# A change to a kernel

A Trainium2 kernel in Tile for eight cores. Each change is traced through the code before it is run; then its result is given, and at the end why.

## The inputs

From the reference program:

~~~python
D_MODEL = 1024
BATCH = 1
SEQ = 256
DEPTH = 1
HEAD_DIM = 64
N_HEADS_SB = 8
N_HEADS_MOBA = 8
D_SB = N_HEADS_SB * HEAD_DIM
D_MOBA = N_HEADS_MOBA * HEAD_DIM
SB_Q_BLOCK = 128
MOBA_BLOCK = 256
MOBA_TOPK = 3
MOBA_Q_CHUNK = 16
REL_BUCKETS = 32
REL_MAX_DIST = 128
N_EXPERTS = 32
TOP_K = 4
D_EXPERT = D_MODEL
SWIGLU_LIMIT = 7.0
SWIGLU_ALPHA = 1.702
RMS_EPS = 1e-6
IN_SPLIT_POINTS = (D_SB, 2 * D_SB, 3 * D_SB, 3 * D_SB + D_MOBA, 3 * D_SB + 2 * D_MOBA, 3 * D_SB + 3 * D_MOBA, 3 * D_SB + 3 * D_MOBA + D_MODEL)
D_IN_PROJ = 3 * D_SB + 3 * D_MOBA + 2 * D_MODEL
kernel_name = "hybrid_stickbreak_moba_moe_block"
_gather_blocks = jax.vmap(jax.vmap(lambda blk, idx: blk[idx]))
_drawn_inputs = setup_float32
def setup_float32(seed: int = 0) -> dict:
    key = jax.random.key(0)
    ks = jax.random.split(key, 15)
    f32 = jnp.float32
    nrm = lambda k, shape, s: jax.random.normal(k, shape, f32) * s
    return {
        "x": nrm(ks[0], (BATCH, SEQ, D_MODEL), 1.0),
        "norm_mix_g": 1.0 + nrm(ks[1], (DEPTH, D_MODEL), 0.02),
        "w_in": nrm(ks[2], (DEPTH, D_MODEL, D_IN_PROJ), D_MODEL ** -0.5),
        "w_proj_sb": nrm(ks[3], (DEPTH, D_SB, D_MODEL), D_SB ** -0.5),
        "w_proj_moba": nrm(ks[4], (DEPTH, D_MOBA, D_MODEL), D_MOBA ** -0.5),
        "w_out": nrm(ks[5], (DEPTH, D_MODEL, D_MODEL), D_MODEL ** -0.5),
        "rel_bias": nrm(ks[6], (REL_BUCKETS, N_HEADS_MOBA), 0.5),
        "norm_ffn_g": 1.0 + nrm(ks[7], (DEPTH, D_MODEL), 0.02),
        "w_router": nrm(ks[8], (DEPTH, D_MODEL, N_EXPERTS), D_MODEL ** -0.5),
        "b_router": nrm(ks[9], (DEPTH, N_EXPERTS), 0.01),
        "w_gate_up": nrm(ks[10], (DEPTH, N_EXPERTS, D_MODEL, 2 * D_EXPERT), D_MODEL ** -0.5),
        "b_gate_up": nrm(ks[11], (DEPTH, N_EXPERTS, 2 * D_EXPERT), 0.02),
        "w_down": nrm(ks[12], (DEPTH, N_EXPERTS, D_EXPERT, D_MODEL), D_EXPERT ** -0.5),
        "b_down": nrm(ks[13], (DEPTH, N_EXPERTS, D_MODEL), 0.02),
        "norm_final_g": 1.0 + nrm(ks[14], (D_MODEL,), 0.02),
    }
def setup_float32(seed=0):
    import zlib
    import numpy as np
    out = dict(_drawn_inputs(seed))
    spreads = {}
    factors = {'b_gate_up': 5.383, 'b_down': 6.134, 'norm_final_g': 2.876}
    for name, (base, spread) in spreads.items():
        noise = np.random.default_rng([zlib.crc32(name.encode()), seed]).standard_normal(out[name].shape)
        drawn = base * np.exp(spread * noise) if base else spread * noise
        out[name] = __import__('jax').numpy.asarray(drawn.astype(out[name].dtype))
    for name, factor in factors.items():
        out[name] = (out[name] * factor).astype(out[name].dtype)
    return out
def setup_inputs():
    return {k: jnp.asarray(v).astype(jnp.bfloat16) for k, v in setup_float32(0).items()}
~~~

## The kernel

This version passes the check below. Parts that the changes do not touch are left out, as marked.

~~~python
import math
import numpy as np
import ml_dtypes
import concourse.bass as bass
from concourse import mybir
from concourse.kernels.custom_comms.mesh import tile_mesh_einops_device
BF = mybir.dt.bfloat16
F32 = mybir.dt.float32
I32 = mybir.dt.int32
A = mybir.AluOpType
AF = mybir.ActivationFunctionType
AX = mybir.AxisListType
G8 = [list(range(8))]
C8 = ("core_a", "core_b", "hbm")
NEG = -1.0e30
NW = 32
CAP = 64
DEPTH = 3
HPT = BF
def input_shard_spec():
    return {
        "w_gate_up": (None, C8, None, None),
        "b_gate_up": (None, C8, None),
        "w_down": (None, C8, None, None),
        "b_down": (None, C8, None),
        "w_proj_sb": (None, None, C8),
        "w_proj_moba": (None, None, C8),
        "w_out": (None, C8, None),
        "rel_bias": (None, C8),
    }
def _buckets():
    n = np.arange(256)
    nf = np.maximum(n, 1).astype(np.float32)
    large = 16 + (np.log(nf / np.float32(16)) / np.float32(math.log(8)) * np.float32(16)).astype(np.int32)
    large = np.minimum(large, 31)
    return np.where(n < 16, n, large)
def _consts():
    i = np.arange(128)
    ident = np.eye(128, dtype=np.float32)
    iota = np.broadcast_to(np.arange(1, CAP + 1, dtype=np.float32)[None, :], (128, CAP))
    m = np.arange(32)
    rsum = np.concatenate([((i[:, None] % 16) * 2 + a == m[None, :]) for a in range(2)], axis=1).astype(np.float32)
    cb = np.concatenate([ident, iota, rsum], axis=1).astype(ml_dtypes.bfloat16)
    oh = np.zeros((33, 384), np.float32)
    b = _buckets()
    for j in range(256):
        oh[b[255 - j], j] = 1.0
    oh[32, 256:] = NEG
    return cb, oh.astype(ml_dtypes.bfloat16)
def overflow(tc, ps, sb, ins, big, hall, gov, bgu, sel, ident, ovt, acc0):
    nc = tc.nc
    hT = sb.tile([128, 8, 256], BF, name="o_hT", tag="B4")
    acc = [sb.tile([128, 1024], F32, name="o_acc", tag=t) for t in ("C4", "F4")]
    ge = sb.tile([128, 2], F32, name="o_ge")
    w = big[:, 2048:4096].rearrange("p (k g c) -> p k g c", k=8, g=2)
    wd = big[:, 4096:5120]
    for a in range(2):
        nc.vector.memset(acc[a][:], 0.0)
    for k in range(8):
        t = ps.tile([128, 256], BF, name="o_t", tag="hpu", bufs=2)
        for a in range(2):
            nc.tensor.transpose(t[:, a * 128:(a + 1) * 128], hall[:, a, k * 128:(k + 1) * 128], ident)
        nc.vector.tensor_copy(hT[:, k, :], t[:])
    gu = ins["w_gate_up"][0].rearrange("e (k p) c -> p e k c", p=128)
    dn = ins["w_down"][0]
    def add(y):
        for a in range(2):
            for u in range(2):
                o = acc[a][:, u * 512:(u + 1) * 512]
                nc.vector.scalar_tensor_tensor(out=o, in0=y[2 * a + u][:], scalar=ge[:, a:a + 1], in1=o, op0=A.mult, op1=A.add)
    def ytiles():
        return [ps.tile([128, 512], F32, name="o_y", tag=t, bufs=n) for t, n in (("y20", 1), ("y21", 1), ("hpu", 2), ("hpu", 2))]
    with tc.For_i(0, 4) as e:
        rows = sb.tile([128, 128], BF, name="o_r", tag="tb")
        nc.vector.tensor_copy(ge[:], gov[:, :, bass.ds(e, 1)].rearrange("p a e -> p (a e)"))
        nc.vector.tensor_copy(rows[:], sel[:, bass.ds(e, 1), :].rearrange("p e c -> p (e c)"))
        with tc.For_i(0, 8) as f:
            for g in range(2):
                nc.scalar.dma_start(out=w[:, :, g, :], in_=gu[:, bass.ds(e, 1), :, bass.ds(f * 128 + g * 1024, 128)].rearrange("p e k c -> p (e k) c"))
            nc.scalar.dma_start(out=wd, in_=dn[bass.ds(e, 1), bass.ds(f * 128, 128), :].rearrange("e p c -> (e p) c"))
            bg = sb.tile([128, 2, 128], BF, name="o_bg", tag="toep")
            for g in range(2):
                nc.vector.tensor_copy(bg[:, g, :], bgu[:, bass.ds(f * 128 + g * 1024, 128)])
            p = ps.tile([128, 2, 256], F32, name="o_p", tag="hpg", bufs=2)
            for g in range(2):
                nc.tensor.matmul(p[:, g, :], lhsT=bg[:, g, :], rhs=rows[:].unsqueeze(1).broadcast_to([128, 2, 128]), start=g == 0, stop=False, skip_group_check=True)
                for k in range(8):
                    nc.tensor.matmul(p[:, g, :], lhsT=w[:, k, g, :], rhs=hT[:, k, :], start=False, stop=k == 7, skip_group_check=True)
            g5 = sb.tile([128, 256], F32, name="o_g", tag="E2")
            uu = sb.tile([128, 256], F32, name="o_u", tag="uu")
            th = sb.tile([128, 256], F32, name="o_h", tag="th")
            ac = sb.tile([128, 256], BF, name="o_a", tag="qT")
            nc.vector.tensor_scalar(out=g5[:], in0=p[:, 0, :], scalar1=7.0, scalar2=0.5, op0=A.min, op1=A.mult)
            nc.scalar.activation(th[:], g5[:], AF.Tanh, scale=1.702)
            nc.vector.tensor_scalar(out=uu[:], in0=p[:, 1, :], scalar1=7.0, scalar2=-7.0, op0=A.min, op1=A.max)
            nc.vector.scalar_tensor_tensor(out=uu[:], in0=uu[:], scalar=1.0, in1=g5[:], op0=A.add, op1=A.mult)
            nc.vector.scalar_tensor_tensor(out=ac[:], in0=th[:], scalar=1.0, in1=uu[:], op0=A.add, op1=A.mult)
            y = ytiles()
            for a in range(2):
                for u in range(2):
                    nc.tensor.matmul(y[2 * a + u][:], lhsT=ac[:, a * 128:(a + 1) * 128], rhs=wd[:, u * 512:(u + 1) * 512], start=True, stop=True)
            add(y)
    for a in range(2):
        nc.vector.tensor_copy(ovt[:, a, :], acc[a][:])
        nc.tensor.matmul(acc0[a][:], lhsT=ident, rhs=ovt[:, a, 0:512], start=False, stop=False, skip_group_check=True)
def kernel(tc, ins, outs):
    nc = tc.nc
    out = outs[0]
    cb_np, oh_np = _consts()
    cb_d = nc.inline_tensor(cb_np, name="cb_const")
    oh_d = nc.inline_tensor(oh_np, name="oh_const")
    pid = nc.partition_id()
    w_in = ins["w_in"]
    x = ins["x"]
    with tc.sbuf_pool(name="wpool", bufs=NW) as wpool, tc.sbuf_pool(name="main", bufs=1) as sb:
        xs = sb.tile([128, 2, 1024], BF, name="xs", tag="A4")
        wi = sb.tile([128, 8, 640], BF, name="wi", tag="D10")
        cb = sb.tile([128, 256], BF, name="cb")
        grm = sb.tile([8, 128], BF, name="grm")
        grf = sb.tile([8, 128], BF, name="grf")
        gm = sb.tile([128, 8], F32, name="gm")
        gf = sb.tile([128, 8], F32, name="gf")
        rb = sb.tile([33, 1], BF, name="rb")
        oh = sb.tile([33, 384], BF, name="oh")
        wv = w_in[0].rearrange("(k p) c -> p k c", p=128)
        def wi_load(eng, src, dst, n=64):
            eng.dma_start(out=wi[:, :, dst:dst + n], in_=wv[:, :, bass.ds(pid * n + src, n)])
        nc.vector.memset(rb[:], 1.0)
        nc.sync.dma_start(out=xs[:, 0, :], in_=x[0, 0:128, :])
        nc.scalar.dma_start(out=cb[:], in_=cb_d[:, :])
        nc.gpsimd.dma_start(out=grm[:], in_=ins["norm_mix_g"][0].rearrange("(k p) -> k p", p=128))
        nc.sync.dma_start(out=xs[:, 1, :], in_=x[0, 128:256, :])
        nc.gpsimd.dma_start(out=rb[0:32, :], in_=ins["rel_bias"][:, :])
        nc.gpsimd.dma_start(out=oh[:], in_=oh_d[:, :])
        wp = sb.tile([128, 2, 4, 128], BF, name="wp", tag="wp2")
        nc.scalar.dma_start(out=wp[:, 0], in_=ins["w_proj_sb"][0].rearrange("(p j) c -> p j c", j=4))
        wi_load(nc.sync, 0, 0)
        wi_load(nc.sync, 1536, 64)
        wi_load(nc.sync, 512, 128)
        wi_load(nc.sync, 2048, 192)
        wi_load(nc.sync, 1024, 256)
        wi_load(nc.sync, 2560, 320)
        wi_load(nc.sync, 3072, 384, 128)
        wi_load(nc.sync, 4096, 512, 128)
        ident = cb[:, 0:128]
        iota = cb[:, 128:192]
        rsum = cb[:, 192:256].rearrange("p (a m) -> p a m", a=2)
        der = sb.tile([128, 6, 128], BF, name="der")
        nones, ones, zmask, tris, ntri, flip = (der[:, n, :] for n in range(6))
        identf = sb.tile([128, 128], F32, name="identf")
        bo = sb.tile([128, 4, 32], F32, name="bo")
        bo1 = sb.tile([128, 32], F32, name="bo1")
        nc.vector.memset(nones, -1.0)
        nc.vector.memset(ones, 1.0)
        def derived():
            nc.gpsimd.affine_select(out=ntri, in_=nones, pattern=[[-1, 128]], base=0, channel_multiplier=1, compare_op=A.is_ge, fill=0.0)
            nc.gpsimd.affine_select(out=flip, in_=ones, pattern=[[1, 128]], base=-127, channel_multiplier=1, compare_op=A.is_equal, fill=0.0)
            nc.gpsimd.tensor_scalar(out=zmask, in0=ntri, scalar1=-NEG, scalar2=None, op0=A.mult)
            nc.gpsimd.tensor_scalar(out=tris, in0=ntri, scalar1=1.0, scalar2=None, op0=A.add)
            nc.gpsimd.tensor_copy(identf[:], ident)
            nc.vector.tensor_reduce(out=bo1[:], in_=ident.rearrange("p (v t) -> p t v", v=4), axis=AX.X, op=A.add)
            nc.vector.tensor_scalar(out=bo[:], in0=bo1[:].unsqueeze(1).broadcast_to([128, 4, 32]), scalar1=1.0 / 1024, scalar2=None, op0=A.mult)
        wo = sb.tile([128, 1024], BF, name="wo", tag="wo2")
        wr = sb.tile([128, 8, 32], BF, name="wr")
        xo = sb.tile([128, 256], BF, name="xo")
        gqs = {}
        gfb = sb.tile([128, 256], BF, name="gfb")
        gn32 = sb.tile([32, 1024], BF, name="gn32")
        brb = sb.tile([32, 32], BF, name="brb")
        bgu = sb.tile([128, 2048], BF, name="bgu")
        bdn = sb.tile([128, 1024], BF, name="bdn")
        def late_loads():
            nc.sync.dma_start(out=wp[:, 1], in_=ins["w_proj_moba"][0].rearrange("(p j) c -> p j c", j=4))
            nc.sync.dma_start(out=wo[:], in_=ins["w_out"][0])
        def late_pool_loads():
            nc.gpsimd.memset(bgu[:], 0.0)
            nc.gpsimd.memset(bdn[:], 0.0)
            nc.gpsimd.dma_start(out=grf[:], in_=ins["norm_ffn_g"][0].rearrange("(k p) -> k p", p=128))
            nc.gpsimd.dma_start(out=wr[:], in_=ins["w_router"][0].rearrange("(k p) e -> p k e", p=128))
            nc.gpsimd.dma_start(out=xo[:], in_=x[0, bass.ds(pid * 32, 32)].rearrange("t (v f) -> v t f", v=4))
            gq = gqs[0] = sb.tile([4, 512], BF, name="gq", tag="dg")
            nc.gpsimd.dma_start(out=gq[:, 0:256], in_=ins["norm_ffn_g"][0].rearrange("(v f) -> v f", v=4))
            nc.gpsimd.dma_start(out=gq[:, 256:512], in_=ins["norm_final_g"][:].rearrange("(v f) -> v f", v=4))
            nc.gpsimd.dma_start(out=brb[:], in_=ins["b_router"][0:1, :].broadcast_to([32, 32]))
            nc.gpsimd.dma_start(out=bgu[0:4, :], in_=ins["b_gate_up"][0])
            nc.gpsimd.dma_start(out=bdn[0:4, :], in_=ins["b_down"][0])
        wch = {}
        stream = []
        def wload(key, src, shape):
            t = wpool.tile(shape, BF, name="wt", tag="w")
            n = 2 if len(wch) < 20 else 1
            w = shape[-1] // n
            for i in range(n):
                d = nc.sync.dma_start(out=t[..., i * w:(i + 1) * w], in_=src[..., i * w:(i + 1) * w])
                back = DEPTH + (len(wch) < 23) + 2 * (shape[-1] == 256)
                if len(stream) >= back:
                    tc.add_manual_dep(d.ins, stream[-back].ins.name, mybir.DependencyInfo(mybir.DependencyClass.Sync, mybir.DependencyReason.DATA))
                stream.append(d)
            wch[key] = t
        def load_gu(e):
            gu = ins["w_gate_up"][0, e].rearrange("(k p) c -> p k c", p=128)
            for k in range(8):
                wload(("g", e, k), gu[:, k, :], [128, 2048])
        def load_dn(e):
            dn = ins["w_down"][0, e].rearrange("(k p) c -> p k c", p=128)
            for u in range(2):
                for f4 in range(2):
                    wload(("d", e, u, f4), dn[:, 4 * f4:4 * f4 + 4, u * 512:(u + 1) * 512], [128, 4, 512])
        def load_dn23():
            dn = ins["w_down"][0].rearrange("e (k p) c -> e p k c", p=128)
            for v in range(4):
                for i, (f0, f1) in enumerate(((0, 6), (6, 8)) if v == 3 else ((0, 8),)):
                    for e in (2, 3):
                        wload(("d", e, v, i), dn[e, :, f0:f1, v * 256:(v + 1) * 256], [128, f1 - f0, 256])
# ... lines 215 to 217 left out
        tiny = sb.tile([1, 8], F32, name="tiny")
        nc.vector.memset(tiny[:], 0.0)
        nc.scalar.activation(tiny[:, 0:1], tiny[:, 1:2], AF.Softplus)
        onesf = sb.tile([128, 128], F32, name="onesf")
        nc.vector.memset(onesf[:], 1.0)
        ep = sb.tile([128, 1], F32, name="ep")
        nc.vector.memset(ep[:], 256e-6)
        epp = sb.tile([1, 1], F32, name="epp")
        nc.vector.memset(epp[:], 1.0)
        mh = sb.tile([128, 2], F32, name="mh")
        nc.vector.memset(mh[:], -0.5)
        ovt = sb.tile([128, 2, 1024], BF, name="ovt")
        vz = sb.tile([128, 2, 2, 2, 128], BF, name="vz")
        nc.gpsimd.memset(vz[:], 0.0)
        gTb = sb.tile([128, 256], BF, name="gTb")
        nc.gpsimd.memset(ovt[:], 0.0)
        nc.gpsimd.memset(gTb[:], 0.0)
        yall = sb.tile([128, 2, 4, 256], BF, name="yall", tag="B4")
        hx = sb.tile([128, 2048], BF, name="hx", tag="F4")
        hall = sb.tile([128, 2, 1024], BF, name="hall", tag="A4")
        gall = sb.tile([128, 2, 32], F32, name="gall")
        with tc.psum_pool(name="psA", bufs=8) as ps, tc.collective(replica_groups=G8, shared_outs=[yall[:], hx[:], hall[:], gall[:]], sems=4) as cc:
            def pst(n, dt=F32, p=128):
                return ps.tile([p, n], dt, name="pt", tag="ps")
            xnT = sb.tile([128, 8, 256], BF, name="xnT", tag="C4")
            sq = sb.tile([128, 1024], BF, name="sq", tag="sq")
            ss = sb.tile([128, 2], F32, name="ss")
            rx = sb.tile([128, 2], F32, name="rx")
            for a in range(2):
                nc.scalar.activation(sq[:], xs[:, a, :], AF.Square, scale=1.0 / 32, accum_out=ss[:, a:a + 1])
            g_t = pst(8, BF)
            nc.tensor.transpose(g_t[:], grm[:], ident[0:8, 0:8])
            nc.vector.tensor_copy(gm[:], g_t[:])
            for a in range(2):
                for k4 in range(2):
                    tp = pst(512, BF)
                    for k in range(4):
                        nc.tensor.transpose(tp[:, k * 128:(k + 1) * 128], xs[:, a, (k4 * 4 + k) * 128:(k4 * 4 + k + 1) * 128], ident)
                    nc.vector.tensor_tensor(out=xnT[:, k4 * 4:k4 * 4 + 4, a * 128:(a + 1) * 128], in0=tp[:].rearrange("p (k t) -> p k t", k=4), in1=gm[:, k4 * 4:k4 * 4 + 4].unsqueeze(2).broadcast_to([128, 4, 128]), op=A.mult)
            nc.gpsimd.tensor_scalar(out=ss[:], in0=ss[:], scalar1=1e-6, scalar2=None, op0=A.add)
            powx = nc.gpsimd.tensor_tensor(out=rx[:], in0=ss[:], in1=mh[:], op=A.pow)
            dg = sb.tile([128, 256], F32, name="dg", tag="dg")
            for a in range(2):
                nc.vector.tensor_scalar(out=dg[:, a * 128:(a + 1) * 128], in0=ident, scalar1=rx[:, a:a + 1], scalar2=None, op0=A.mult)
            tb_ps = pst(512)
            nc.tensor.matmul(tb_ps[0:1, 0:384], lhsT=rb[:], rhs=oh[:], start=True, stop=True)
            tb = sb.tile([1, 384], BF, name="tb")
            nc.vector.tensor_copy(tb[:], tb_ps[0:1, 0:384])
            toep = sb.tile([128, 256], BF, name="toep")
            row = tb[0:1, 0:1]
            tsrc = bass.AP(tensor=row.tensor, offset=row.offset, ap=[list(row.ap[0]), [1, 128], [1, 256]])
            tload = nc.gpsimd.dma_start(out=toep[:], in_=tsrc)
            derived()
            with tc.issue_after(tload.ins):
                late_pool_loads()
            q_ps, k_ps = pst(256), pst(256)
            v_ps = pst(256)
            for k in range(8):
                nc.tensor.matmul(q_ps[:], lhsT=wi[:, k, 0:128], rhs=xnT[:, k, :], start=k == 0, stop=k == 7)
            rb_ps = pst(256)
            nc.tensor.matmul(rb_ps[:], lhsT=onesf[:], rhs=dg[:], start=True, stop=True)
            rB = sb.tile([128, 256], F32, name="rB")
# ... lines 280 to 282 left out
            qT = sb.tile([128, 256], BF, name="qT")
            kT = sb.tile([128, 256], BF, name="kT")
# ... lines 285 to 300 left out
            def vd(n, a, m):
                return vz[:, n, a, m, :].rearrange("p (q m j) -> p m q j", m=2, j=4)[:, m]
# ... lines 303 to 307 left out
            sp = sb.tile([128, 384], BF, name="sp")
            spf = sb.tile([128, 384], F32, name="spf", tag="spf")
            spl = sb.tile([128, 384], BF, name="spl")
# ... lines 311 to 321 left out
            mx = sb.tile([128, 2], F32, name="mx")
            sm = sb.tile([128, 2], F32, name="sm")
            pr = sb.tile([128, 384], BF, name="pr")
# ... lines 325 to 328 left out
            at = sb.tile([128, 384], BF, name="at")
            nc.scalar.activation(at[:], z_ps[:, 0:384], AF.Exp)
            atl = sb.tile([128, 384], BF, name="atl")
            nc.scalar.activation(spf[:], z_ps[:, 0:384], AF.Exp)
            nc.vector.tensor_tensor(out=atl[:], in0=spf[:], in1=at[:], op=A.subtract)
            nc.vector.reciprocal(sm[:], sm[:])
            for a, (lo, hi) in enumerate(rng):
                nc.vector.tensor_scalar(out=pr[:, lo:hi], in0=pr[:, lo:hi], scalar1=sm[:, a:a + 1], scalar2=None, op0=A.mult)
            pT_ps = pst(384, BF)
            for i in range(3):
                nc.tensor.transpose(pT_ps[:, i * 128:(i + 1) * 128], pr[:, i * 128:(i + 1) * 128], ident)
            pT = sb.tile([128, 384], BF, name="pT")
            nc.vector.tensor_copy(pT[:], pT_ps[:])
            y_ps = pst(256)
            for n, (v_, a_) in enumerate(((0, at), (1, at), (0, atl))):
                nc.tensor.matmul(y_ps[:], lhsT=vz[:, v_, 0, 0, :], rhs=a_[:, 0:256], start=n == 0, stop=False, skip_group_check=True)
# ... lines 345 to 348 left out
            yT = sb.tile([128, 256], BF, name="yT", tag="yT")
            nc.vector.tensor_copy(yT[:], y_ps[:])
            inc = cc.remote_dma_broadcast_einops(yall[:].rearrange("p m j f -> p (m j) f"), yT[:], remote_sem=cc.sems[0], repeat="R (q x) f -> S (R q) x f", sizes={"q": 16, "x": 8})
            cc.wait_inc(cc.sems[0], inc, acquire=[yall[:]])
            g_ps = pst(512)
            for m in range(2):
                for k in range(8):
                    nc.tensor.matmul(g_ps[:, m * 256:(m + 1) * 256], lhsT=wi[:, k, 384 + m * 128:512 + m * 128], rhs=xnT[:, k, :], start=k == 0, stop=k == 7)
            ge = sb.tile([128, 512], F32, name="ge", tag="E2")
            nc.vector.tensor_tensor(out=ge[:].rearrange("p (m t) -> p m t", m=2), in0=g_ps[:].rearrange("p (m t) -> p m t", m=2), in1=rB[:].unsqueeze(1).broadcast_to([128, 2, 256]), op=A.mult)
            nc.scalar.activation(ge[:], ge[:], AF.Tanh, scale=0.5)
            m_ps = pst(256)
            m2_ps = pst(256)
            for m, o_ in enumerate((m_ps, m2_ps)):
                for j in range(4):
                    nc.tensor.matmul(o_[:], lhsT=wp[:, m, j, :], rhs=yall[:, m, j, :], start=j == 0, stop=j == 3)
            mg = sb.tile([128, 256], F32, name="mg", tag="spf")
            mg2 = sb.tile([128, 256], F32, name="mg2")
            mT = sb.tile([128, 256], BF, name="mT")
            nc.vector.scalar_tensor_tensor(out=mg[:], in0=ge[:, 0:256], scalar=1.0, in1=m_ps[:], op0=A.add, op1=A.mult)
            nc.vector.scalar_tensor_tensor(out=mg2[:], in0=ge[:, 256:512], scalar=1.0, in1=m2_ps[:], op0=A.add, op1=A.mult)
            mL = sb.tile([128, 256], BF, name="mL")
            nc.vector.tensor_tensor(out=mg[:], in0=mg[:], in1=mg2[:], op=A.add)
            nc.scalar.copy(mT[:], mg[:])
            nc.vector.tensor_tensor(out=mL[:], in0=mg[:], in1=mT[:], op=A.subtract)
            hp = sb.tile([128, 4, 2, 256], HPT, name="hp", tag="C4")
            for hh in range(2):
                for a in range(2):
                    o_ps = pst(512)
                    nc.tensor.matmul(o_ps[:], lhsT=mT[:, a:a + 255:2], rhs=wo[:, hh * 512:(hh + 1) * 512], start=True, stop=False)
                    nc.tensor.matmul(o_ps[:], lhsT=mL[:, a:a + 255:2], rhs=wo[:, hh * 512:(hh + 1) * 512], start=False, stop=True)
                    if a == 0:
                        nc.vector.tensor_copy(hp[:, 2 * hh:2 * hh + 2, a, :], o_ps[:].rearrange("p (v f) -> p v f", v=2))
                    else:
                        nc.scalar.copy(hp[:, 2 * hh:2 * hh + 2, a, :], o_ps[:].rearrange("p (v f) -> p v f", v=2))
            inc = cc.remote_dma_broadcast_einops(hx[:], hp[:].rearrange("p v a f -> p (v a f)"), remote_sem=cc.sems[1], rearrange="R (S p) f -> S (R p) f", sizes={"p": 16})
            selv = sb.tile([4, 128], BF, name="selv", tag="tb")
            nc.vector.tensor_copy(selv[:].rearrange("p (v t) -> p v t", v=4), ident[0:4, 0:4].unsqueeze(2).broadcast_to([4, 4, 32]))
            gb_ps = pst(256)
            nc.tensor.matmul(gb_ps[:], lhsT=selv[:], rhs=gqs[0][:, 0:256], start=True, stop=True)
            nc.scalar.copy(gfb[:], gb_ps[:])
            for u in range(2):
                gn_ps = pst(512)
                for i in range(2):
                    v = 2 * u + i
                    nc.tensor.matmul(gn_ps[0:32, i * 256:(i + 1) * 256], lhsT=selv[:, v * 32:(v + 1) * 32], rhs=gqs[0][:, 256:512], start=i == 0, stop=i == 1, skip_group_check=True)
                nc.scalar.copy(gn32[:, u * 512:(u + 1) * 512], gn_ps[0:32, :])
            cc.wait_inc(cc.sems[1], inc, acquire=[hx[:]])
            hr_ps = pst(256)
            for v in range(4):
                for a in range(2):
                    nc.tensor.matmul(hr_ps[v * 32:(v + 1) * 32, :], lhsT=rsum[:, a, :], rhs=hx[:, v * 512 + a * 256:v * 512 + a * 256 + 256], start=a == 0, stop=a == 1, tile_position=(0, v * 32), skip_group_check=True)
            gf_t = pst(8, BF)
            nc.tensor.transpose(gf_t[:], grf[:], ident[0:8, 0:8])
            nc.vector.tensor_copy(gf[:], gf_t[:])
            wrf = sb.tile([128, 8, 32], F32, name="wrf", tag="dg")
            nc.gpsimd.tensor_tensor(out=wrf[:], in0=wr[:], in1=gf[:].unsqueeze(2).broadcast_to([128, 8, 32]), op=A.mult)
            h = sb.tile([128, 256], F32, name="h")
            nc.vector.scalar_tensor_tensor(out=h[:], in0=hr_ps[:], scalar=0.5, in1=xo[:], op0=A.mult, op1=A.add)
            ssh = sb.tile([128, 1], F32, name="ssh")
            nc.scalar.activation(sq[:, 0:256], h[:], AF.Square, accum_out=ssh[:])
            hT_ps = pst(256)
            for b in range(2):
                nc.tensor.transpose(hT_ps[:, b * 128:(b + 1) * 128], h[:, b * 128:(b + 1) * 128], identf[:])
            rh_ps = pst(1)
            nc.tensor.matmul(rh_ps[:], lhsT=bo[:].rearrange("p v t -> p (v t)"), rhs=ssh[:], start=True, stop=True)
            rh = sb.tile([128, 1], F32, name="rh")
            nc.vector.tensor_scalar(out=rh[:], in0=rh_ps[:], scalar1=1e-6, scalar2=None, op0=A.add)
            nc.gpsimd.tensor_tensor(out=rh[:], in0=rh[:], in1=mh[:, 0:1], op=A.pow)
            hn = sb.tile([128, 256], BF, name="hn")
            hT = sb.tile([128, 256], F32, name="hT", tag="spf")
            nc.vector.tensor_copy(hT[:], hT_ps[:])
            nc.vector.scalar_tensor_tensor(out=hn[:], in0=h[:], scalar=rh[:, 0:1], in1=gfb[:], op0=A.mult, op1=A.mult)
            inch = 0
            for v in range(4):
                inch += cc.remote_dma_broadcast_einops(hall[:, :, v * 256:(v + 1) * 256], hn[v * 32:(v + 1) * 32, :], remote_sem=cc.sems[2], repeat="R (p a) f -> S (R p) a f", sizes={"a": 2, "p": 16})
            l_ps = pst(32)
            for k in range(8):
                lo = k % 2 * 128 + k // 2 * 32
                nc.tensor.matmul(l_ps[0:32, :], lhsT=hT[:, lo:lo + 32], rhs=wrf[:, k, :], start=k == 0, stop=k == 7)
            lg = sb.tile([32, 32], F32, name="lg")
            nc.vector.scalar_tensor_tensor(out=lg[:], in0=l_ps[0:32, :], scalar=rh[0:32, 0:1], in1=brb[:], op0=A.mult, op1=A.add)
            m8 = sb.tile([32, 8], F32, name="m8")
            nc.vector.max(m8[:], lg[:])
            nm = sb.tile([32, 1], F32, name="nm")
            nc.vector.tensor_scalar(out=nm[:], in0=m8[:, 0:1], scalar1=-1.0, scalar2=None, op0=A.mult)
            el = sb.tile([32, 32], F32, name="el")
            nc.scalar.activation(el[:], lg[:], AF.Exp, bias=nm[:])
            sg = sb.tile([32, 1], F32, name="sg")
            eg = sb.tile([32, 32], F32, name="eg")
            nc.vector.scalar_tensor_tensor(out=eg[:], in0=lg[:], scalar=m8[:, 3:4], in1=el[:], op0=A.is_ge, op1=A.mult, accum_out=sg[:])
            nc.vector.reciprocal(sg[:], sg[:])
            gt = sb.tile([32, 32], F32, name="gt")
            nc.vector.tensor_scalar(out=gt[:], in0=eg[:], scalar1=sg[:], scalar2=None, op0=A.mult)
            inc = cc.remote_dma_broadcast_einops(gall[:], gt[:], remote_sem=cc.sems[3], repeat="R (p a) f -> S (R p) a f", sizes={"a": 2, "p": 16})
            cc.wait_inc(cc.sems[3], inc, acquire=[gall[:]])
            cc.wait_inc(cc.sems[2], inch, acquire=[hall[:]])
            gl = sb.tile([128, 2, 4], F32, name="gl")
            nc.vector.tensor_copy(gl[:], gall[:, :, bass.ds(pid * 4, 4)])
            mkb = sb.tile([128, 2, 4], BF, name="mkb")
            nc.vector.tensor_scalar(out=mkb[:], in0=gl[:], scalar1=0.0, scalar2=None, op0=A.is_gt)
            glb = sb.tile([128, 2, 4], BF, name="glb")
            nc.vector.tensor_copy(glb[:], gl[:])
            pos_ps = pst(8)
            nc.tensor.matmul(pos_ps[:, 0:8], lhsT=tris, rhs=mkb[:].rearrange("p a e -> p (a e)"), start=True, stop=False, skip_group_check=True)
            nc.tensor.matmul(pos_ps[:, 4:8], lhsT=ones, rhs=mkb[:, 0, :], start=False, stop=True, skip_group_check=True)
            pm = sb.tile([128, 8], F32, name="pm")
            nc.vector.scalar_tensor_tensor(out=pm[:], in0=pos_ps[:], scalar=1.0, in1=mkb[:].rearrange("p a e -> p (a e)"), op0=A.add, op1=A.mult)
            cnt_ps = pst(4)
            for a in range(2):
                nc.tensor.matmul(cnt_ps[:], lhsT=ones, rhs=mkb[:, a, :], start=a == 0, stop=a == 1)
            cmax = sb.tile([1, 1], F32, name="cmax")
            nc.vector.tensor_reduce(out=cmax[:], in_=cnt_ps[0:1, :], axis=AX.X, op=A.max)
            cint = sb.tile([1, 1], I32, name="cint")
            nc.vector.tensor_copy(cint[:], cmax[:])
            gov = sb.tile([128, 2, 4], F32, name="gov")
            nc.vector.scalar_tensor_tensor(out=gov[:].rearrange("p a e -> p (a e)"), in0=pm[:], scalar=float(CAP), in1=gl[:].rearrange("p a e -> p (a e)"), op0=A.is_gt, op1=A.mult)
            P = sb.tile([128, 2, 4, CAP], BF, name="P")
            nc.vector.tensor_tensor(out=P[:].rearrange("p a e c -> p (a e) c"), in0=iota.unsqueeze(1).broadcast_to([128, 8, CAP]), in1=pm[:].unsqueeze(2).broadcast_to([128, 8, CAP]), op=A.is_equal)
            big = sb.tile([128, 5120], BF, name="big", tag="D10")
            hg = big[:, 0:2048].rearrange("p (k c) -> p k c", k=8)
            for k2 in range(4):
                gp = pst(512)
                for kk in range(2):
                    k = k2 * 2 + kk
# ... lines 474 to 479 left out
            sel = sb.tile([128, 4, 128], BF, name="sel")
            nc.vector.tensor_copy(sel[:], ident[:, 0:4].unsqueeze(2).broadcast_to([128, 4, 128]))
            PT = sb.tile([128, 2, 256], BF, name="PT", tag="wo2")
# ... lines 483 to 490 left out
            gsl = sb.tile([128, 2], F32, name="gsl")
# ... lines 492 to 497 left out
        with tc.psum_pool(name="psB", bufs=1) as ps:
# ... lines 499 to 501 left out
            def gate_up(e):
                hp2 = [ps.tile([128, 8, CAP], F32, name="hps", tag=t, bufs=2) for t in ("hpg", "hpu")]
# ... lines 504 to 509 left out
                g5 = sb.tile([128, 8, CAP], F32, name="g5", tag="E2")
                uu = sb.tile([128, 8, CAP], F32, name="uu", tag="uu")
                th = sb.tile([128, 8, CAP], F32, name="th", tag="th")
                ac = sb.tile([128, 8, CAP], BF, name="ac", tag="wp2") if e == 2 else sb.tile([128, 8, CAP], BF, name="ac", tag="ac", bufs=2)
# ... lines 514 to 520 left out
            def down(j, y2, w, es=(0, 1)):
                for f in range(8):
                    for i in es:
                        nc.tensor.matmul(y2[64 * i:64 * i + 64, :], lhsT=acs[2 * j + i][:, f, :], rhs=w(2 * j + i, f), start=f == 0, stop=f == 7, skip_group_check=True)
            ssf = sb.tile([32, 4], F32, name="ssf")
            ssp = sb.tile([32, 1], F32, name="ssp")
            hhl = sb.tile([128, 2, 256], BF, name="hhl", tag="dg")
            nc.gpsimd.tensor_copy(hhl[:, 0, :], h[:])
            nc.gpsimd.tensor_tensor(out=hhl[:, 1, :], in0=h[:], in1=hhl[:, 0, :], op=A.subtract)
            zero = sb.tile([128, 32], BF, name="zero", tag="yT")
            nc.gpsimd.memset(zero[:], 0.0)
            yc2 = sb.tile([128, 128], BF, name="yc2", tag="tb")
            accs = {}
            incs = {}
            def acc_of(u, ov):
                tags = ("hpg", "hpu") if u else ("acc0", "acc1")
                accs[u] = [ps.tile([128, 512], F32, name="acc", tag=t, bufs=2 if u else 1) for t in tags]
                for a in range(2):
                    nc.tensor.matmul(accs[u][a][:], lhsT=gTb[:, a * 128:(a + 1) * 128], rhs=bdn[:, u * 512:(u + 1) * 512], start=True, stop=False, skip_group_check=True)
                    if ov:
                        nc.tensor.matmul(accs[u][a][:], lhsT=ident, rhs=ovt[:, a, u * 512:(u + 1) * 512], start=False, stop=False, skip_group_check=True)
            def combine(c0, c1, j):
                u = c0 // 512
                for a in range(2):
                    nc.tensor.matmul(accs[u][a][:, c0 - u * 512:c1 - u * 512], lhsT=PT[:, j, a * 128:(a + 1) * 128], rhs=yb[j][:, c0:c1], start=False, stop=j == 1, skip_group_check=True)
            def send(v):
                res = big[:, 2048 + v * 512:2560 + v * 512]
                nc.vector.tensor_copy(res[:, 0:256], accs[v // 2][0][:, v % 2 * 256:v % 2 * 256 + 256])
                nc.scalar.copy(res[:, 256:512], accs[v // 2][1][:, v % 2 * 256:v % 2 * 256 + 256])
                incs[v] = cc.remote_dma_broadcast_einops(rx2[:, v, :], res, remote_sem=cc.sems[v], rearrange="R (S p) f -> S (R p) f", sizes={"p": 16})
            def receive(v):
                cc.wait_inc(cc.sems[v], incs[v], acquire=[rx2[:, v, :]])
                for a in range(2):
                    nc.tensor.matmul(rrs[v], lhsT=rsum[:, a, :], rhs=rx2[:, v, a * 256:(a + 1) * 256], start=False, stop=a == 1, skip_group_check=True)
# ... lines 555 to 557 left out
            E = mybir.EngineType
# ... lines 559 to 561 left out
            rx2 = sb.tile([128, 4, 512], BF, name="rx2", tag="B4")
            fall = sb.tile([128, 4, 2, 256], BF, name="fall", tag="F4")
            yba = sb.tile([128, 2, 1024], BF, name="yba", tag="C4")
            yb = [yba[:, 0, :], yba[:, 1, :]]
            with tc.collective(replica_groups=G8, shared_outs=[rx2[:], fall[:]], sems=8) as cc:
                with tc.manual_schedule(engines={mybir.EngineType.PE}):
# ... lines 568 to 571 left out
                    for u in range(2):
                        y2 = ps.tile([128, 512], F32, name="y2", tag=f"y2{u}")
# ... lines 574 to 583 left out
                    def rr_of(vs, tag, bufs):
                        t = ps.tile([32, 512], F32, name="rr", tag=tag, bufs=bufs)
                        for i, v in enumerate(vs):
                            rrs[v] = t[:, i * 256:(i + 1) * 256]
                            for n in range(2):
                                nc.tensor.matmul(rrs[v], lhsT=ident[:, v * 32:(v + 1) * 32], rhs=hhl[:, n, :], start=i + n == 0, stop=False, skip_group_check=True)
                    rr_of((0, 1), "hpg", 2)
                    nc.scalar.activation(tiny[:, 4:5], th3[0][0:1, 0, 0:1], AF.Sqrt, bias=epp[0:1, :], scale=0.0)
                    def wsl(v, c0=0, c1=256):
                        def w(e, f):
                            i = int(v == 3 and f >= 6)
                            return wch[("d", e, v, i)][:, f - 6 * i, c0:c1]
                        return w
                    def warm(n):
                        for _ in range(n):
                            nc.tensor.matmul(rrs[0], lhsT=zero[:], rhs=gTb[:], start=False, stop=False, skip_group_check=True)
                    warm(10)
                    for v in range(3):
                        y2 = ps.tile([128, 256], F32, name="y2", tag=f"y2{v % 2}")
# ... lines 603 to 614 left out
                    ya = ps.tile([128, 128], F32, name="y2a", tag="y21")
                    yc = ps.tile([128, 128], F32, name="y2b", tag="hpu", bufs=2)
# ... lines 617 to 634 left out
                rrg = sb.tile([32, 4, 256], F32, name="rrg", tag="A4")
                fo = sb.tile([32, 4, 256], BF, name="fo", tag="th")
                def square(v):
                    nc.scalar.activation(sq[0:32, 0:256], rrs[v], AF.Square, accum_out=ssf[:, v:v + 1])
                def gain(v):
                    nc.vector.tensor_tensor(out=rrg[:, v, :], in0=rrs[v], in1=gn32[:, v * 256:(v + 1) * 256], op=A.mult)
# ... lines 641 to 649 left out
                rf = sb.tile([32, 1], F32, name="rf")
# ... lines 651 to 665 left out
~~~

## The check

Each version is built for the chip and then run in the instruction-level simulator with its race detector on. The run must end, and the outputs must be finite and agree with the reference within bounds. A version can fail by a data race, a semaphore race, a deadlock, NaN or inf, wrong values, a read of memory that it has not written, or a refusal by the build. The simulator fills memory that was never written with NaN and refuses most reads of bytes that still belong to an earlier tile. Tile gives a tile its slot at its first write; tiles of one tag take their slots in the order in which the code first writes them, while other ready work may be reordered; a deadlock over slots is found when the kernel is built.

## Change 1, to the kernel above

~~~diff
--- before.py
+++ after.py
@@ -35,18 +35,12 @@
     large = np.minimum(large, 31)
     return np.where(n < 16, n, large)
 def _consts():
-    i = np.arange(128)
-    ident = np.eye(128, dtype=np.float32)
-    iota = np.broadcast_to(np.arange(1, CAP + 1, dtype=np.float32)[None, :], (128, CAP))
-    m = np.arange(32)
-    rsum = np.concatenate([((i[:, None] % 16) * 2 + a == m[None, :]) for a in range(2)], axis=1).astype(np.float32)
-    cb = np.concatenate([ident, iota, rsum], axis=1).astype(ml_dtypes.bfloat16)
     oh = np.zeros((33, 384), np.float32)
     b = _buckets()
     for j in range(256):
         oh[b[255 - j], j] = 1.0
     oh[32, 256:] = NEG
-    return cb, oh.astype(ml_dtypes.bfloat16)
+    return oh.astype(ml_dtypes.bfloat16)
 def overflow(tc, ps, sb, ins, big, hall, gov, bgu, sel, ident, ovt, acc0):
     nc = tc.nc
     hT = sb.tile([128, 8, 256], BF, name="o_hT", tag="B4")
@@ -106,30 +100,37 @@
 def kernel(tc, ins, outs):
     nc = tc.nc
     out = outs[0]
-    cb_np, oh_np = _consts()
-    cb_d = nc.inline_tensor(cb_np, name="cb_const")
-    oh_d = nc.inline_tensor(oh_np, name="oh_const")
+    oh_d = nc.inline_tensor(_consts(), name="oh_const")
     pid = nc.partition_id()
     w_in = ins["w_in"]
     x = ins["x"]
     with tc.sbuf_pool(name="wpool", bufs=NW) as wpool, tc.sbuf_pool(name="main", bufs=1) as sb:
         xs = sb.tile([128, 2, 1024], BF, name="xs", tag="A4")
         wi = sb.tile([128, 8, 640], BF, name="wi", tag="D10")
-        cb = sb.tile([128, 256], BF, name="cb")
+        zid = sb.tile([128, 384], BF, name="zid")
+        iotat = sb.tile([128, CAP], BF, name="iotat")
+        rsumt = sb.tile([128, 64], BF, name="rsumt")
+        xsel = sb.tile([128, 2, 32], BF, name="xsel")
+        iotai = sb.tile([128, CAP], I32, name="iotai", tag="mg2")
         grm = sb.tile([8, 128], BF, name="grm")
-        grf = sb.tile([8, 128], BF, name="grf")
         gm = sb.tile([128, 8], F32, name="gm")
-        gf = sb.tile([128, 8], F32, name="gf")
+        gf = sb.tile([128, 8], BF, name="gf")
         rb = sb.tile([33, 1], BF, name="rb")
         oh = sb.tile([33, 384], BF, name="oh")
         wv = w_in[0].rearrange("(k p) c -> p k c", p=128)
         def wi_load(eng, src, dst, n=64):
             eng.dma_start(out=wi[:, :, dst:dst + n], in_=wv[:, :, bass.ds(pid * n + src, n)])
+        der = sb.tile([128, 6, 128], BF, name="der")
+        nones, ones, zmask, tris, ntri, flip = (der[:, n, :] for n in range(6))
+        ident = zid[:, 128:256]
+        iota = iotat[:]
+        rsum = rsumt[:].rearrange("p (a m) -> p a m", a=2)
+        nc.vector.memset(ones, 1.0)
+        nc.gpsimd.affine_select(out=ident, in_=ones, pattern=[[-1, 128]], base=0, channel_multiplier=1, compare_op=A.is_equal, fill=0.0)
         nc.vector.memset(rb[:], 1.0)
         nc.sync.dma_start(out=xs[:, 0, :], in_=x[0, 0:128, :])
-        nc.scalar.dma_start(out=cb[:], in_=cb_d[:, :])
         nc.gpsimd.dma_start(out=grm[:], in_=ins["norm_mix_g"][0].rearrange("(k p) -> k p", p=128))
-        nc.sync.dma_start(out=xs[:, 1, :], in_=x[0, 128:256, :])
+        nc.scalar.dma_start(out=xs[:, 1, :], in_=x[0, 128:256, :])
         nc.gpsimd.dma_start(out=rb[0:32, :], in_=ins["rel_bias"][:, :])
         nc.gpsimd.dma_start(out=oh[:], in_=oh_d[:, :])
         wp = sb.tile([128, 2, 4, 128], BF, name="wp", tag="wp2")
@@ -142,27 +143,29 @@
         wi_load(nc.sync, 2560, 320)
         wi_load(nc.sync, 3072, 384, 128)
         wi_load(nc.sync, 4096, 512, 128)
-        ident = cb[:, 0:128]
-        iota = cb[:, 128:192]
-        rsum = cb[:, 192:256].rearrange("p (a m) -> p a m", a=2)
-        der = sb.tile([128, 6, 128], BF, name="der")
-        nones, ones, zmask, tris, ntri, flip = (der[:, n, :] for n in range(6))
-        identf = sb.tile([128, 128], F32, name="identf")
         bo = sb.tile([128, 4, 32], F32, name="bo")
         bo1 = sb.tile([128, 32], F32, name="bo1")
         nc.vector.memset(nones, -1.0)
-        nc.vector.memset(ones, 1.0)
+        nc.vector.memset(zid[:, 0:128], 0.0)
+        nc.vector.memset(zid[:, 256:384], 0.0)
+        nc.vector.memset(rsumt[:], 0.0)
         def derived():
             nc.gpsimd.affine_select(out=ntri, in_=nones, pattern=[[-1, 128]], base=0, channel_multiplier=1, compare_op=A.is_ge, fill=0.0)
             nc.gpsimd.affine_select(out=flip, in_=ones, pattern=[[1, 128]], base=-127, channel_multiplier=1, compare_op=A.is_equal, fill=0.0)
             nc.gpsimd.tensor_scalar(out=zmask, in0=ntri, scalar1=-NEG, scalar2=None, op0=A.mult)
             nc.gpsimd.tensor_scalar(out=tris, in0=ntri, scalar1=1.0, scalar2=None, op0=A.add)
-            nc.gpsimd.tensor_copy(identf[:], ident)
+            nc.gpsimd.iota(iotai[:], pattern=[[1, CAP]], base=1, channel_multiplier=0)
+            nc.gpsimd.tensor_copy(iotat[:], iotai[:])
+            for a in range(2):
+                nc.gpsimd.tensor_scalar(out=xsel[:, a, :], in0=zid[:, bass.ds(pid * 32 + 128 * (1 - a), 32)], scalar1=2.0, scalar2=None, op0=A.mult)
+            t16 = sb.tile([128, 16], F32, name="t16")
+            nc.vector.tensor_reduce(out=t16[:], in_=ident.rearrange("p (g q) -> p q g", q=16), axis=AX.X, op=A.add)
+            for a in range(2):
+                nc.vector.tensor_copy(rsum[:, a, :].rearrange("p (q b) -> p b q", b=2)[:, a], t16[:])
             nc.vector.tensor_reduce(out=bo1[:], in_=ident.rearrange("p (v t) -> p t v", v=4), axis=AX.X, op=A.add)
             nc.vector.tensor_scalar(out=bo[:], in0=bo1[:].unsqueeze(1).broadcast_to([128, 4, 32]), scalar1=1.0 / 1024, scalar2=None, op0=A.mult)
         wo = sb.tile([128, 1024], BF, name="wo", tag="wo2")
         wr = sb.tile([128, 8, 32], BF, name="wr")
-        xo = sb.tile([128, 256], BF, name="xo")
         gqs = {}
         gfb = sb.tile([128, 256], BF, name="gfb")
         gn32 = sb.tile([32, 1024], BF, name="gn32")
@@ -175,9 +178,8 @@
         def late_pool_loads():
             nc.gpsimd.memset(bgu[:], 0.0)
             nc.gpsimd.memset(bdn[:], 0.0)
-            nc.gpsimd.dma_start(out=grf[:], in_=ins["norm_ffn_g"][0].rearrange("(k p) -> k p", p=128))
-            nc.gpsimd.dma_start(out=wr[:], in_=ins["w_router"][0].rearrange("(k p) e -> p k e", p=128))
-            nc.gpsimd.dma_start(out=xo[:], in_=x[0, bass.ds(pid * 32, 32)].rearrange("t (v f) -> v t f", v=4))
+            nc.gpsimd.dma_start(out=gf[:], in_=ins["norm_ffn_g"][0].rearrange("(p k) -> p k", k=8))
+            nc.gpsimd.dma_start(out=wr[:], in_=ins["w_router"][0].rearrange("(p k) e -> p k e", k=8))
             gq = gqs[0] = sb.tile([4, 512], BF, name="gq", tag="dg")
             nc.gpsimd.dma_start(out=gq[:, 0:256], in_=ins["norm_ffn_g"][0].rearrange("(v f) -> v f", v=4))
             nc.gpsimd.dma_start(out=gq[:, 256:512], in_=ins["norm_final_g"][:].rearrange("(v f) -> v f", v=4))
@@ -226,15 +228,13 @@
         nc.vector.memset(epp[:], 1.0)
         mh = sb.tile([128, 2], F32, name="mh")
         nc.vector.memset(mh[:], -0.5)
-        ovt = sb.tile([128, 2, 1024], BF, name="ovt")
         vz = sb.tile([128, 2, 2, 2, 128], BF, name="vz")
         nc.gpsimd.memset(vz[:], 0.0)
         gTb = sb.tile([128, 256], BF, name="gTb")
-        nc.gpsimd.memset(ovt[:], 0.0)
         nc.gpsimd.memset(gTb[:], 0.0)
         yall = sb.tile([128, 2, 4, 256], BF, name="yall", tag="B4")
         hx = sb.tile([128, 2048], BF, name="hx", tag="F4")
-        hall = sb.tile([128, 2, 1024], BF, name="hall", tag="A4")
+        hall = sb.tile([128, 2, 1024], BF, name="hall")
         gall = sb.tile([128, 2, 32], F32, name="gall")
         with tc.psum_pool(name="psA", bufs=8) as ps, tc.collective(replica_groups=G8, shared_outs=[yall[:], hx[:], hall[:], gall[:]], sems=4) as cc:
             def pst(n, dt=F32, p=128):
@@ -371,6 +371,10 @@
             nc.vector.tensor_tensor(out=mg[:], in0=mg[:], in1=mg2[:], op=A.add)
             nc.scalar.copy(mT[:], mg[:])
             nc.vector.tensor_tensor(out=mL[:], in0=mg[:], in1=mT[:], op=A.subtract)
+            hr_ps = pst(256)
+            for v in range(4):
+                for a in range(2):
+                    nc.tensor.matmul(hr_ps[v * 32:(v + 1) * 32, :], lhsT=xsel[:, a, :], rhs=xs[:, a, v * 256:(v + 1) * 256], start=a == 0, stop=False, tile_position=(0, v * 32), skip_group_check=True)
             hp = sb.tile([128, 4, 2, 256], HPT, name="hp", tag="C4")
             for hh in range(2):
                 for a in range(2):
@@ -382,7 +386,9 @@
                     else:
                         nc.scalar.copy(hp[:, 2 * hh:2 * hh + 2, a, :], o_ps[:].rearrange("p (v f) -> p v f", v=2))
             inc = cc.remote_dma_broadcast_einops(hx[:], hp[:].rearrange("p v a f -> p (v a f)"), remote_sem=cc.sems[1], rearrange="R (S p) f -> S (R p) f", sizes={"p": 16})
-            selv = sb.tile([4, 128], BF, name="selv", tag="tb")
+            ovt = sb.tile([128, 2, 1024], BF, name="ovt", tag="A4")
+            nc.gpsimd.memset(ovt[:], 0.0)
+            selv = sb.tile([4, 128], BF, name="selv")
             nc.vector.tensor_copy(selv[:].rearrange("p (v t) -> p v t", v=4), ident[0:4, 0:4].unsqueeze(2).broadcast_to([4, 4, 32]))
             gb_ps = pst(256)
             nc.tensor.matmul(gb_ps[:], lhsT=selv[:], rhs=gqs[0][:, 0:256], start=True, stop=True)
@@ -394,22 +400,15 @@
                     nc.tensor.matmul(gn_ps[0:32, i * 256:(i + 1) * 256], lhsT=selv[:, v * 32:(v + 1) * 32], rhs=gqs[0][:, 256:512], start=i == 0, stop=i == 1, skip_group_check=True)
                 nc.scalar.copy(gn32[:, u * 512:(u + 1) * 512], gn_ps[0:32, :])
             cc.wait_inc(cc.sems[1], inc, acquire=[hx[:]])
-            hr_ps = pst(256)
             for v in range(4):
                 for a in range(2):
-                    nc.tensor.matmul(hr_ps[v * 32:(v + 1) * 32, :], lhsT=rsum[:, a, :], rhs=hx[:, v * 512 + a * 256:v * 512 + a * 256 + 256], start=a == 0, stop=a == 1, tile_position=(0, v * 32), skip_group_check=True)
-            gf_t = pst(8, BF)
-            nc.tensor.transpose(gf_t[:], grf[:], ident[0:8, 0:8])
-            nc.vector.tensor_copy(gf[:], gf_t[:])
+                    nc.tensor.matmul(hr_ps[v * 32:(v + 1) * 32, :], lhsT=rsum[:, a, :], rhs=hx[:, v * 512 + a * 256:v * 512 + a * 256 + 256], start=False, stop=a == 1, tile_position=(0, v * 32), skip_group_check=True)
             wrf = sb.tile([128, 8, 32], F32, name="wrf", tag="dg")
             nc.gpsimd.tensor_tensor(out=wrf[:], in0=wr[:], in1=gf[:].unsqueeze(2).broadcast_to([128, 8, 32]), op=A.mult)
             h = sb.tile([128, 256], F32, name="h")
-            nc.vector.scalar_tensor_tensor(out=h[:], in0=hr_ps[:], scalar=0.5, in1=xo[:], op0=A.mult, op1=A.add)
+            nc.vector.tensor_scalar(out=h[:], in0=hr_ps[:], scalar1=0.5, scalar2=None, op0=A.mult)
             ssh = sb.tile([128, 1], F32, name="ssh")
             nc.scalar.activation(sq[:, 0:256], h[:], AF.Square, accum_out=ssh[:])
-            hT_ps = pst(256)
-            for b in range(2):
-                nc.tensor.transpose(hT_ps[:, b * 128:(b + 1) * 128], h[:, b * 128:(b + 1) * 128], identf[:])
             rh_ps = pst(1)
             nc.tensor.matmul(rh_ps[:], lhsT=bo[:].rearrange("p v t -> p (v t)"), rhs=ssh[:], start=True, stop=True)
             rh = sb.tile([128, 1], F32, name="rh")
@@ -417,15 +416,14 @@
             nc.gpsimd.tensor_tensor(out=rh[:], in0=rh[:], in1=mh[:, 0:1], op=A.pow)
             hn = sb.tile([128, 256], BF, name="hn")
             hT = sb.tile([128, 256], F32, name="hT", tag="spf")
-            nc.vector.tensor_copy(hT[:], hT_ps[:])
+            nc.vector.transpose(out=hT[:].rearrange("p (k t) -> p k t", k=8), in_=h[:].rearrange("p (j k) -> p k j", k=8))
             nc.vector.scalar_tensor_tensor(out=hn[:], in0=h[:], scalar=rh[:, 0:1], in1=gfb[:], op0=A.mult, op1=A.mult)
             inch = 0
             for v in range(4):
                 inch += cc.remote_dma_broadcast_einops(hall[:, :, v * 256:(v + 1) * 256], hn[v * 32:(v + 1) * 32, :], remote_sem=cc.sems[2], repeat="R (p a) f -> S (R p) a f", sizes={"a": 2, "p": 16})
             l_ps = pst(32)
             for k in range(8):
-                lo = k % 2 * 128 + k // 2 * 32
-                nc.tensor.matmul(l_ps[0:32, :], lhsT=hT[:, lo:lo + 32], rhs=wrf[:, k, :], start=k == 0, stop=k == 7)
+                nc.tensor.matmul(l_ps[0:32, :], lhsT=hT[:, k * 32:k * 32 + 32], rhs=wrf[:, k, :], start=k == 0, stop=k == 7)
             lg = sb.tile([32, 32], F32, name="lg")
             nc.vector.scalar_tensor_tensor(out=lg[:], in0=l_ps[0:32, :], scalar=rh[0:32, 0:1], in1=brb[:], op0=A.mult, op1=A.add)
             m8 = sb.tile([32, 8], F32, name="m8")
~~~

### Trace

1. Hunks in order.
 - `_consts` loses ident, iota and rsum; only `oh` stays an inline tensor.
 - `cb` goes. `zid` [128,384], `iotat`, `rsumt`, `xsel` and `iotai` (tag `mg2`) arrive. `grf` goes and `gf` becomes BF. `der` moves up, `ident` is `zid[:, 128:256]` by `affine_select`, and `xs[:, 1, :]` loads from the scalar queue.
 - `identf` goes. `zid`'s flanks and `rsumt` are zeroed. `derived()` builds iota, `xsel`, `t16` and rsum. `xo` goes.
 - `gf` and `wr` load in `(p k)` order.
 - `ovt` moves to tag `A4`, later; `hall` gets its own slot.
 - `hr_ps` moves up and takes eight matmuls of `xsel` and `xs`; the later eight drop `start`. `selv` leaves tag `tb`.
 - `h` becomes 0.5 times `hr_ps`. The PE transposes of `h` become `nc.vector.transpose`, and the router matmuls take 32-column slices in order.

2. Space. Added bytes per partition: zid 768, iotat 128, rsumt 128, xsel 128, t16 64, hall 4096, selv 256, total 5568. Freed: cb 512, xo 512, identf 512, grf 256, ovt's own slot 4096, gf 16, total 5904. `iotai` needs 256 bytes and `mg2` already has 1024. The sum shrinks by 336 bytes before padding.

3. Is `ident` right, and written before use? `pattern=[[-1, 128]]`, `channel_multiplier=1`, `is_equal` keeps `ones` where p - j = 0 and fills 0 elsewhere. Partition 0 keeps column 0, partition 64 column 64, partition 127 column 127. `ones` is memset on the line above, and `ident` precedes `g_t`'s transpose in the code. Both are tile accesses that Tile orders. Pool touches only SBUF here.

4. Does `xsel` pick the right tokens, in bounds? The start is `pid * 32 + 128 * (1 - a)`. For pid 0, a=0 starts at 128, ident columns 0..31; a=1 starts at 0, zeros. For pid 3, a=0 starts at 224, ident columns 96..127; a=1 starts at 96, still zeros. For pid 4, a=0 starts at 256, zeros; a=1 starts at 128, ident columns 0..31, which are tokens 128..159. For pid 7, a=0 spans 352..383, the last column of `zid`. All 384 columns are written: two vector memsets and the `affine_select`. The output is 32 columns, all written.

5. Does rsum match the old constant, 1 where (p%16)*2+a = m? `t16[p, q]` sums ident over eight groups and is 1 where p%16 = q. For a=0 it goes to even columns of block 0, for a=1 to odd columns of block 1. Partition 17, a=1: q=1, column 3; the old rule gives 1*2+1 = 3. The other columns come from `nc.vector.memset(rsumt[:], 0.0)`. Equal.

6. iota: base 1, 64 steps, channel multiplier 0 gives 1..64 as int32, exact in BF. `iotai` shares tag `mg2`, and `mg2` is written much later, after `iotat` was copied. The copy depends on nothing that `mg2` feeds, so no slot cycle.

7. Tag `A4`: the order of first writes is `xs`, `ovt`, `rrg`. The last printed reads of `xs` are the new matmuls with `rhs=xs[:, a, v * 256:(v + 1) * 256]`; the `ovt` memset comes after them. Can the memset block Pool in a cycle? It waits for PE matmuls that need `xsel`, built earlier on Pool, and an `hr_ps` bank. Neither needs later Pool work. `rrg` is written in `gain`, defined and called after the PE block that combines `ovt`; the calls themselves are left out. `overflow` reads `hall` and writes `ovt`, now distinct slots, so `hall`'s longer life no longer touches `rrg`.

8. `hall` as a remote target: nothing else holds its slot, so early remote writes meet no earlier local tile. `cc.wait_inc(cc.sems[2], inch, acquire=[hall[:]])` still stands before its printed readers. No semaphore amount changed.

9. PSUM of `hr_ps`. In quadrant v the a=0 matmul has `start=True`, a=1 has none, then two rsum matmuls without start. The Trainium skill's PSUM page says the start clears bits only over the bank in the quadrants written, so quadrants 0..3 do not disturb each other, and the pool's eight slots of one bank each keep other groups in other banks. Does holding it longer starve the pool? After `hr_ps` come four `o_ps`, `gb_ps` and two `gn_ps`: eight tiles with it. The next is `rh_ps`, whose matmul needs `ssh`, hence `h`, which is `hr_ps`'s last read. Even strict rotation gives no wait in a circle.

10. Values of `h`: 2x from `scalar1=2.0` times BF x is exact in fp32, plus the sum, times 0.5, equals old 0.5*sum + x up to rounding. Row v*32+j, column f is token pid*32+j, feature v*256+f, the old layout of `xo`.

11. Router layout. Input view `"p (j k) -> p k j"` has element h[p, j*8+k]. The vector engine transposes 32x32 blocks, so hT[v*32+j, k*32+t] = h[v*32+t, j*8+k], feature v*256+j*8+k. `wr` at partition p = v*32+j, index k holds row p*8+k, the same feature. k=0 reads columns 0..31, k=4 128..159, k=7 224..255; all 256 are written. `gf` has the same order. Is a 32-bit strided transpose legal? The Trainium skill states the 32x32 limit and SBUF to SBUF, which [128, 8, 32] meets; it does not say whether fp32 is barred. This stays the one open point, along with the builder's treatment of three dimensions.

12. `gf` BF loaded from BF input: no cast. `wrf` multiplies BF by BF into F32 on Pool, SBUF only. `selv` in its own slot is fully written. Removed `cb`, `xo`, `grf` and `identf` have no printed reader left; left-out lines (285 to 348 in part) cannot be checked for `identf`.

13. Weighing. The index algebra, bounds, slots and bank groups all close. The riskiest access is the fp32 block transpose of `h`, whose values close by `rearrange("(p k) e -> p k e", k=8)`; a build refusal there is the leading alternative. The forecast is a pass.

Verdict before the run: it passes the check (chance of passing: 84 in 100).

### Result

The version passed the check.

## Why change 1 passed

A near version deadlocked:

~~~text
concourse.bass_interp.DeadlockException: Deadlock detected!
Tile hall_256 (needed by I-262, InstRemoteDMABroadcastHostgenTriggerAnt from kernel.py::241) is waiting for a slot of tag 'A4' of pool 'main' (bufs=1); all of that tag's slots are held by xs_107.
Tile wrf_533 (needed by I-534, InstTensorTensor from kernel.py::407) is waiting for a slot of tag 'dg' of pool 'main' (bufs=1); all of that tag's slots are held by gq_326.
Tile zero_657 (needed by I-658, InstMemset from kernel.py::529) is waiting for a slot of tag 'yT' of pool 'main' (bufs=1); all of that tag's slots are held by yT_441.
[cut]
~~~

From that version to this one:

~~~diff
--- before.py
+++ after.py
@@ -229,13 +229,11 @@
         mh = sb.tile([128, 2], F32, name="mh")
         nc.vector.memset(mh[:], -0.5)
-        ovt = sb.tile([128, 2, 1024], BF, name="ovt")
         vz = sb.tile([128, 2, 2, 2, 128], BF, name="vz")
         nc.gpsimd.memset(vz[:], 0.0)
         gTb = sb.tile([128, 256], BF, name="gTb")
-        nc.gpsimd.memset(ovt[:], 0.0)
         nc.gpsimd.memset(gTb[:], 0.0)
         yall = sb.tile([128, 2, 4, 256], BF, name="yall", tag="B4")
         hx = sb.tile([128, 2048], BF, name="hx", tag="F4")
-        hall = sb.tile([128, 2, 1024], BF, name="hall", tag="A4")
+        hall = sb.tile([128, 2, 1024], BF, name="hall")
         gall = sb.tile([128, 2, 32], F32, name="gall")
         with tc.psum_pool(name="psA", bufs=8) as ps, tc.collective(replica_groups=G8, shared_outs=[yall[:], hx[:], hall[:], gall[:]], sems=4) as cc:
@@ -389,4 +387,6 @@
                         nc.scalar.copy(hp[:, 2 * hh:2 * hh + 2, a, :], o_ps[:].rearrange("p (v f) -> p v f", v=2))
             inc = cc.remote_dma_broadcast_einops(hx[:], hp[:].rearrange("p v a f -> p (v a f)"), remote_sem=cc.sems[1], rearrange="R (S p) f -> S (R p) f", sizes={"p": 16})
+            ovt = sb.tile([128, 2, 1024], BF, name="ovt", tag="A4")
+            nc.gpsimd.memset(ovt[:], 0.0)
             selv = sb.tile([4, 128], BF, name="selv")
             nc.vector.tensor_copy(selv[:].rearrange("p (v t) -> p v t", v=4), ident[0:4, 0:4].unsqueeze(2).broadcast_to([4, 4, 32]))
~~~

The easiest place to break was tag `A4`, where `xs` now lives longer: the new matmuls read `rhs=xs[:, a, v * 256:(v + 1) * 256]` after the merge, while before the change the last printed reads were early transposes.

In the near version `hall` was still in `A4`. Counted from the hunk header, the message's `kernel.py::241` is the `with tc.psum_pool(...)`, `tc.collective(...)` line: the collective's opening trigger I-262 needs `hall`'s slot, held by `xs_107`. The release of `xs` needs the `hr_ps` matmuls. Likely link, unnamed by the message: `hr_ps` is first written after `m_ps` in tag `ps`, `m_ps` needs `yall`, and `yall` arrives only through that collective. The waits on `wrf` and `zero` look downstream.

Here `hall = sb.tile([128, 2, 1024], BF, name="hall")` has its own slot, so opening needs nothing from `xs`. `ovt` takes `A4` instead; its local memset can wait for `xs`, since neither the opening nor the `hx` send needs `ovt`. The original kept `hall` in `A4` safely because the transposes needed no exchange.

The rule, from the message and Tile's slot behaviour: a shared output that has no earlier write takes its slot when the collective opens, so that slot must come free without waiting for that collective. Nothing from the near version reaches a chip.

The trace in hindsight. Steps 7 and 8 decided it: `ovt` follows `xs` in `A4` without a cycle, and nothing else holds `hall`'s slot. The account is incomplete: step 8 weighs only early remote writes, never that the opening trigger itself needs `hall`'s slot, and step 7 omits that `hr_ps` waits in tag order behind `m_ps`, hence on `yall`. Step 13 put the main risk in the fp32 block transpose, which the pass shows the builder and simulator accept; the chip is not thereby settled. The byte sums, 5568 added and 5904 freed, recount correctly. Steps 7 and 12 touched left-out lines and said so; the pass shows no hidden reader of `identf` remained.

To carry over. When a change moves a tile's last read past an exchange, check whether any shared output of that collective shares its one-slot tag: the collective's opening needs that slot before the exchange can run.
